# Filler matmuls between the contraction steps of the last expert's down projection

A Trainium2 kernel in Tile, reviewed for correctness before it was run.

## The reference

~~~python
import math
import jax, jax.numpy as jnp
from jax import lax
import numpy as np
D_MODEL = 2048
BATCH = 1
SEQ = 256
DEPTH = 1
MIX_WIDTH = D_MODEL
ATTN_WIDTH = MIX_WIDTH // 2
POOL_WIDTH = MIX_WIDTH - ATTN_WIDTH
N_DIFF_HEADS = 8
DIFF_HEAD_DIM = ATTN_WIDTH // N_DIFF_HEADS // 2
DIFF_V_DIM = 2 * DIFF_HEAD_DIM
POOL_WINDOWS = (2, 4, 8, 16)
N_POOL_GROUPS = len(POOL_WINDOWS)
POOL_GROUP_DIM = POOL_WIDTH // N_POOL_GROUPS
IN_WIDTH = 3 * ATTN_WIDTH + POOL_WIDTH
N_EXPERT_GROUPS = 4
EXPERTS_PER_GROUP = 8
N_EXPERTS = N_EXPERT_GROUPS * EXPERTS_PER_GROUP
TOP_K_FINE = 2
D_FF_EXPERT = D_MODEL // 4
Q_BLOCK = 128
RMS_EPS = 1e-6
NEG_INF = -1e30
kernel_name = "hymba_diffattn_pool_hmoe_block"
def rmsnorm(x, g):
    xf = x.astype(jnp.float32)
    y = xf * lax.rsqrt(jnp.mean(xf * xf, axis=-1, keepdims=True) + RMS_EPS)
    return (y * g.astype(jnp.float32)).astype(x.dtype)
def alibi_slopes(n_heads):
    return jnp.exp2(-8.0 * jnp.arange(1, n_heads + 1, dtype=jnp.float32) / n_heads)
def diff_attention(q, k, v, lam, subln_g, lam_init):
    B, S = q.shape[0], q.shape[1]
    nb = S // Q_BLOCK
    q1 = q[:, :, :, 0].transpose(0, 2, 1, 3)
    q2 = q[:, :, :, 1].transpose(0, 2, 1, 3)
    k1 = k[:, :, :, 0].transpose(0, 2, 1, 3)
    k2 = k[:, :, :, 1].transpose(0, 2, 1, 3)
    vh = v.transpose(0, 2, 1, 3)
    scale = DIFF_HEAD_DIM ** -0.5
    slopes = alibi_slopes(N_DIFF_HEADS)
    key_pos = jnp.arange(S, dtype=jnp.int32)
    def to_blocks(t):
        return t.reshape(B, N_DIFF_HEADS, nb, Q_BLOCK, -1).transpose(2, 0, 1, 3, 4)
    def block(args):
        q1i, q2i, bi = args
        qpos = bi * Q_BLOCK + jnp.arange(Q_BLOCK, dtype=jnp.int32)
        dist = qpos[:, None] - key_pos[None, :]
        bias = jnp.where(dist[None] >= 0,
                         -slopes[:, None, None] * dist[None].astype(jnp.float32),
                         NEG_INF)
        s1 = jnp.einsum('bhqd,bhkd->bhqk', q1i, k1).astype(jnp.float32) * scale + bias
        s2 = jnp.einsum('bhqd,bhkd->bhqk', q2i, k2).astype(jnp.float32) * scale + bias
        a = jax.nn.softmax(s1, axis=-1) - lam * jax.nn.softmax(s2, axis=-1)
        return jnp.einsum('bhqk,bhkv->bhqv', a.astype(vh.dtype), vh)
    out = lax.map(block, (to_blocks(q1), to_blocks(q2), jnp.arange(nb, dtype=jnp.int32)))
    out = out.transpose(1, 2, 0, 3, 4).reshape(B, N_DIFF_HEADS, S, DIFF_V_DIM)
    out = rmsnorm(out, subln_g) * (1.0 - lam_init)
    return out.transpose(0, 2, 1, 3).reshape(B, S, ATTN_WIDTH)
def pool_mixer(u, pool_w, pool_scale):
    B, S = u.shape[0], u.shape[1]
    ug = u.reshape(B, S, N_POOL_GROUPS, POOL_GROUP_DIM)
    pos = jnp.arange(S, dtype=jnp.int32)
    outs = []
    for gi, w in enumerate(POOL_WINDOWS):
        ch = ug[:, :, gi, :].astype(jnp.float32)
        csum = jnp.pad(jnp.cumsum(ch, axis=1), ((0, 0), (1, 0), (0, 0)))
        lag = jnp.pad(csum, ((0, 0), (w - 1, 0), (0, 0)))[:, :S]
        count = jnp.minimum(pos + 1, w).astype(jnp.float32)
        mean = (csum[:, 1:] - lag) / count[None, :, None]
        outs.append(mean - ch)
    pooled = jnp.stack(outs, axis=2).astype(u.dtype)
    mixed = jnp.einsum('bsgc,gce->bsge', pooled, pool_w)
    return mixed.reshape(B, S, POOL_WIDTH) * pool_scale
def hierarchical_moe(xn, w_coarse, b_coarse, w_fine, b_fine, w_gate, w_up, w_down):
    B, S, D = xn.shape
    T = B * S
    xt = xn.reshape(T, D)
    tok = jnp.arange(T, dtype=jnp.int32)
    coarse = jnp.einsum('td,dg->tg', xt, w_coarse).astype(jnp.float32) + b_coarse.astype(jnp.float32)
    gsel = jnp.argmax(coarse, axis=-1)
    p_group = jax.nn.softmax(coarse, axis=-1)[tok, gsel]
    fine = jnp.einsum('td,gde->tge', xt, w_fine).astype(jnp.float32) + b_fine.astype(jnp.float32)[None]
    fine_sel = fine[tok, gsel]
    top_v, top_i = lax.top_k(fine_sel, TOP_K_FINE)
    wts = jax.nn.softmax(top_v, axis=-1) * p_group[:, None]
    eidx = gsel[:, None] * EXPERTS_PER_GROUP + top_i
    combine = jnp.sum(jax.nn.one_hot(eidx, N_EXPERTS, dtype=jnp.float32) * wts[..., None], axis=1)
    combine = combine.astype(xn.dtype)
    y = jnp.zeros((T, D), dtype=xn.dtype)
    for g in range(N_EXPERT_GROUPS):
        sl = slice(g * EXPERTS_PER_GROUP, (g + 1) * EXPERTS_PER_GROUP)
        hg = jnp.einsum('td,edf->tef', xt, w_gate[sl])
        hu = jnp.einsum('td,edf->tef', xt, w_up[sl])
        h = jax.nn.silu(hg) * hu * combine[:, sl, None]
        y = y + jnp.einsum('tef,efd->td', h, w_down[sl])
    return y.reshape(B, S, D)
def setup_inputs(seed: int = 0) -> dict:
    key = jax.random.key(seed)
    ks = jax.random.split(key, 20)
    f32 = jnp.float32
    L, D = DEPTH, D_MODEL
    def nrm(k, shape, scale):
        return jax.random.normal(k, shape, f32) * scale
    return {
        "x": jax.random.normal(ks[0], (BATCH, SEQ, D), f32),
        "norm1_g": 1.0 + nrm(ks[1], (L, D), 0.02),
        "w_in": nrm(ks[2], (L, D, IN_WIDTH), D ** -0.5),
        "lambda_q1": nrm(ks[3], (L, DIFF_HEAD_DIM), 0.1),
        "lambda_k1": nrm(ks[4], (L, DIFF_HEAD_DIM), 0.1),
        "lambda_q2": nrm(ks[5], (L, DIFF_HEAD_DIM), 0.1),
        "lambda_k2": nrm(ks[6], (L, DIFF_HEAD_DIM), 0.1),
        "subln_g": 1.0 + nrm(ks[7], (L, DIFF_V_DIM), 0.02),
        "pool_w": nrm(ks[8], (L, N_POOL_GROUPS, POOL_GROUP_DIM, POOL_GROUP_DIM), POOL_GROUP_DIM ** -0.5),
        "pool_scale": 1.0 + nrm(ks[9], (L, POOL_WIDTH), 0.1),
        "w_out": nrm(ks[10], (L, MIX_WIDTH, D), MIX_WIDTH ** -0.5),
        "norm2_g": 1.0 + nrm(ks[11], (L, D), 0.02),
        "w_coarse": nrm(ks[12], (L, D, N_EXPERT_GROUPS), D ** -0.5),
        "b_coarse": nrm(ks[13], (L, N_EXPERT_GROUPS), 0.01),
        "w_fine": nrm(ks[14], (L, N_EXPERT_GROUPS, D, EXPERTS_PER_GROUP), D ** -0.5),
        "b_fine": nrm(ks[15], (L, N_EXPERT_GROUPS, EXPERTS_PER_GROUP), 0.01),
        "w_gate": nrm(ks[16], (L, N_EXPERTS, D, D_FF_EXPERT), D ** -0.5),
        "w_up": nrm(ks[17], (L, N_EXPERTS, D, D_FF_EXPERT), D ** -0.5),
        "w_down": nrm(ks[18], (L, N_EXPERTS, D_FF_EXPERT, D), D_FF_EXPERT ** -0.5),
        "final_norm_g": 1.0 + nrm(ks[19], (D,), 0.02),
    }
def reference(x, norm1_g, w_in, lambda_q1, lambda_k1, lambda_q2, lambda_k2, subln_g,
              pool_w, pool_scale, w_out, norm2_g, w_coarse, b_coarse, w_fine, b_fine,
              w_gate, w_up, w_down, final_norm_g):
    B, S, D = x.shape
    h = x
    for l in range(DEPTH):
        lam_init = 0.8 - 0.6 * math.exp(-0.3 * l)
        xn = rmsnorm(h, norm1_g[l])
        proj = jnp.einsum('bsd,de->bse', xn, w_in[l])
        q = proj[..., :ATTN_WIDTH].reshape(B, S, N_DIFF_HEADS, 2, DIFF_HEAD_DIM)
        k = proj[..., ATTN_WIDTH:2 * ATTN_WIDTH].reshape(B, S, N_DIFF_HEADS, 2, DIFF_HEAD_DIM)
        v = proj[..., 2 * ATTN_WIDTH:3 * ATTN_WIDTH].reshape(B, S, N_DIFF_HEADS, DIFF_V_DIM)
        u = proj[..., 3 * ATTN_WIDTH:]
        lam = (jnp.exp(jnp.sum(lambda_q1[l].astype(jnp.float32) * lambda_k1[l].astype(jnp.float32)))
               - jnp.exp(jnp.sum(lambda_q2[l].astype(jnp.float32) * lambda_k2[l].astype(jnp.float32)))
               + lam_init)
        attn_out = diff_attention(q, k, v, lam, subln_g[l], lam_init)
        pool_out = pool_mixer(u, pool_w[l], pool_scale[l])
        mixed = jnp.concatenate([attn_out, pool_out], axis=-1)
        h = h + jnp.einsum('bsm,md->bsd', mixed, w_out[l])
        hn = rmsnorm(h, norm2_g[l])
        h = h + hierarchical_moe(hn, w_coarse[l], b_coarse[l], w_fine[l], b_fine[l],
                                 w_gate[l], w_up[l], w_down[l])
    return rmsnorm(h, final_norm_g)
_drawn_inputs = setup_inputs
def setup_inputs(seed=0):
    import zlib
    import numpy as np
    out = dict(_drawn_inputs(seed))
    spreads = {}
    factors = {'lambda_q2': 54.732,
     'subln_g': 3.14,
     'b_coarse': 30.129,
     'b_fine': 13.991,
     'final_norm_g': 8.466,
     'norm2_g': 3.24}
    for name, (base, spread) in spreads.items():
        noise = np.random.default_rng([zlib.crc32(name.encode()), seed]).standard_normal(out[name].shape)
        drawn = base * np.exp(spread * noise) if base else spread * noise
        out[name] = __import__('jax').numpy.asarray(drawn.astype(out[name].dtype))
    for name, factor in factors.items():
        out[name] = (out[name] * factor).astype(out[name].dtype)
    return out
~~~

## The kernel before

This version passed the check below.

Parts that the change does not touch are left out, as marked.

~~~python
import math
from contextlib import ExitStack
import concourse.bass as bass
import concourse.tile as tile
from concourse import mybir
from concourse.masks import make_identity
from concourse._compat import with_exitstack
F32 = mybir.dt.float32
F32R = mybir.dt.float32r
BF16 = mybir.dt.bfloat16
I32 = mybir.dt.int32
AF = mybir.ActivationFunctionType
OP = mybir.AluOpType
AX = mybir.AxisListType
P = 128
T = 2
S = 256
D = 2048
KT = D // P
NCK = 512
NH = 8
HD = 64
VD = 128
NG = 4
EG = 8
NE = NG * EG
FF = 512
NR = NG + NE
C = 32
EB = P // C
EPS = 1e-6
GU_ORDER = ([(h, m) for h in range(2) for m in range(2)], [(h, m) for m in range(2) for h in range(2)])
WINDOWS = (2, 4, 8, 16)
LAM_INIT = 0.8 - 0.6 * math.exp(-0.3 * 0)
N1, N2, N3 = 4, 3, 1
UN = 4096
AHEAD = 3
@with_exitstack
def hybrid_block(ctx: ExitStack, tc: tile.TileContext, x, xT, par, lam4d, rbias, w_in, pool_w, w_out, w_out_b,
                 w_gate, w_up, w_down, out):
    nc = tc.nc
    SB = lambda name, side, bufs=1: tc.tile_pool(name=name, bufs=bufs, side=side, reuse_waits="tile")
# ... lines 43 to 48 left out
    def PS(name):
        return psum.enter_context(tc.tile_pool(name=name, bufs=4, space=bass.MemoryType.PSUM, reuse_waits="tile"))
# ... lines 51 to 53 left out
    def bank(name):
        return psB.tile([P, 512], F32, tag="b", name=name)
    def wunit(name):
        return wpool.tile([P, UN], F32, tag="w", name=name, bufs=N1)
    pv = const.tile([P, 4 * KT + KT * NR + 9], F32, name="par")
# ... lines 59 to 81 left out
    for j in range(4):
        xr = front.tile([P, 4, S], F32, tag="t4", name=f"xraw{j}", bufs=4)
# ... lines 84 to 102 left out
    lam4 = front.tile([P, 4, HD], F32, name="lam4")
    nc.sync.dma_start(lam4, lam4d[None].to_broadcast([P, 4, HD]))
    rb = const.tile([P, NR], F32, name="rb")
    nc.sync.dma_start(rb, rbias.to_broadcast([P, NR]))
    ones_b = const.tile([P, P], BF16, name="ones_b")
    nc.vector.memset(ones_b, 1.0)
    zero_b = front.tile([P, NCK], BF16, tag="k1", name="zero_b")
    nc.vector.memset(zero_b, 0.0)
    def keep_warm(rhs, n, name):
        pw_ = bank(name)
        for _ in range(n):
            nc.tensor.matmul(pw_[:, 0:rhs.shape[-1]], ones_b, rhs, start=True, stop=True)
    keep_warm(zero_b, 10, "warm0")
    nc.scalar.activation(const.tile([P, 1], F32, tag="root", name="exp0", bufs=2), ones_b[:, 0:1], AF.Exp)
    ident = const.tile([P, P], F32, name="ident")
    make_identity(nc, ident)
    ip = front.tile([P, 3 * P], I32, name="ip")
    negd = front.tile([P, 3 * P], F32, name="negd")
# ... lines 121 to 126 left out
    ones = const.tile([P, P], F32, name="ones")
    nc.vector.memset(ones, 1.0)
    tri_b = const.tile([P, P], BF16, name="tri_b")
    nc.vector.tensor_scalar(tri_b, ip[:, 0:P], 0.0, None, op0=OP.is_ge)
    iota_s = const.tile([P, EB, C], F32, name="iota_s")
    nc.gpsimd.iota(iota_s, pattern=[[0, EB], [1, C]], base=1, channel_multiplier=0,
                   allow_small_or_imprecise_dtypes=True)
    low = const.tile([P, EG, EG], F32, name="low")
# ... lines 135 to 137 left out
    iota_m = const.tile([P, NG], F32, name="iota_m")
    nc.gpsimd.iota(iota_m, pattern=[[1, NG]], base=-NG, channel_multiplier=0,
                   allow_small_or_imprecise_dtypes=True)
    sel = const.tile([P, C], F32, name="sel")
# ... lines 142 to 144 left out
    def rsqrt(pool, dst, ssq, n, tag):
        shp = list(ssq.shape)
        a = pool.tile(shp, F32, tag=tag + "a", name=tag + "a")
        nc.vector.tensor_scalar(a, ssq, 1.0 / n, EPS, op0=OP.mult, op1=OP.add)
        h = pool.tile(shp, I32, tag=tag + "h", name=tag + "h")
        nc.vector.tensor_scalar(h, a.bitcast(I32), 1, None, op0=OP.logical_shift_right)
        nc.vector.tensor_scalar(dst.bitcast(I32), h, -1.0, float(0x5F3759DF), op0=OP.mult, op1=OP.add)
        q = pool.tile(shp, F32, tag=tag + "q", name=tag + "q")
# ... lines 153 to 156 left out
    def rsqrt_of(dst, a, tag):
        q = const.tile(list(a.shape), F32, tag=tag + "q", name=tag + "q", bufs=2)
# ... lines 159 to 164 left out
    def load_root(after):
        nc.scalar.activation(const.tile([P, 1], F32, tag="root", name="root", bufs=2), after, AF.Sqrt, scale=0.0)
    xhi = [front.tile([P, 8, S], F32R, name=f"xhi{i}") for i in range(2)]
    xlo = [front.tile([P, 8, S], F32R, name=f"xlo{i}") for i in range(2)]
# ... lines 169 to 173 left out
    mhi = [mpool.tile([P, 8, S], F32R, tag="m", name=f"mhi{i}", bufs=4) for i in range(2)]
    mlo = [mpool.tile([P, 8, S], F32R, tag="m", name=f"mlo{i}", bufs=4) for i in range(2)]
# ... lines 176 to 179 left out
    def split(s_):
# ... lines 181 to 185 left out
        hi, lo = (stage.tile([P, NCK], F32R, tag=n, name=f"{n}{s_}", bufs=AHEAD + 1)
# ... lines 187 to 191 left out
    def multiply(s_):
# ... lines 193 to 196 left out
        if first:
            accs[c] = [psA.tile([P, NCK], F32, tag="acc", name=f"acc{c}_{t}")[:, 0:n] for t in range(2)]
        for kk in range(ks):
            k = (4 * orders[c][jj] + i) * ks + kk
            st, sp = first and kk == 0, last and kk == ks - 1
            ahi, alo = ((v[k // 8][:, k % 8, :] for v in (xhi, xlo)) if c < 8 else
                        (v[k // 8][:, k % 8, :] for v in (mhi, mlo)))
# ... lines 204 to 209 left out
            else:
                for ct in range(4):
                    o = accs[c][ct // 2][:, ct % 2 * S:ct % 2 * S + S]
                    wh, wl = whi[:, kk, ct * P:(ct + 1) * P], wlo[:, kk, ct * P:(ct + 1) * P]
                    for l, r, b, e in ((wh, ahi, st and ct % 2 == 0, False), (wh, alo, False, False),
                                       (wl, ahi, False, sp)):
                        nc.tensor.matmul(o, l, r, start=b, stop=e, skip_group_check=True)
# ... lines 217 to 222 left out
    ssq1 = const.tile([P, T], F32, tag="ss", name="ssq1")
    ssq1p = const.tile([P, T, 4], F32, tag="ssq", name="ssq1p")
    rstd1 = const.tile([P, T], F32, tag="rstd", name="rstd1")
    rrow = front.tile([P, S], F32, name="rrow")
    rrow2 = rrow[:, None, :].to_broadcast([P, 2, S])
    nlam = const.tile([P, 1], F32, name="nlam")
    inv = front.tile([P, 16], F32, name="inv")
    def x_squares(t):
        for n in range(4):
            cs = slice(n * NCK, (n + 1) * NCK)
            nc.scalar.activation(xt[t][:, cs], xt[t][:, cs], AF.Square, accum_out=ssq1p[:, t, n:n + 1])
    at(24)(lambda: x_squares(0))
    at(26)(lambda: x_squares(1))
    @at(28)
    def _():
        nc.vector.tensor_reduce(ssq1, ssq1p, axis=AX.X, op=OP.add)
        rsqrt(const, rstd1, ssq1, D, "n")
        dg = front.tile([P, T, P], F32, tag="k1", name="dg")
# ... lines 241 to 248 left out
    vt = front.tile([P, T, 8 * VD], F32, name="vt")
    def evac_v(c):
        for t in range(T):
            nc.vector.tensor_scalar(vt[:, t, c * NCK:(c + 1) * NCK], accs[c][t], rstd1[:, t:t + 1], None,
                                    op0=OP.mult)
    at(32)(lambda: evac_v(1))
    @at(36)
    def _():
        lj, ls = lam4[:, 0::2, :], const.tile([P, 2], F32, name="ls")
# ... lines 258 to 268 left out
    def evac_qk(c, i):
        d = qk[c, i] = front.tile([P, 4, S], F32, tag="t4", name=f"{'qk'[i]}{c}", bufs=4)
# ... lines 271 to 277 left out
    def scores(h):
        c = h // 4
        if h % 4 == 0:
            heads[c] = front.tile([P, 4, T, VD], F32, tag="t4", name=f"o{c}", bufs=4)
            sums[c] = front.tile([P, 4, T], F32, tag="ss", name=f"ss{c}", bufs=2)
        q, k = (qk[c, i][:, h % 4, :] for i in range(2))
        s = front.tile([P, 2, 3 * P], F32, tag="s", name=f"s{h}", bufs=2)
# ... lines 285 to 292 left out
        nm = front.tile([P, 2, 2], F32, tag="nm", name=f"nm{h}", bufs=2)
        sm = front.tile([P, 2, 2], F32, tag="sm", name=f"sm{h}", bufs=2)
# ... lines 295 to 307 left out
    def turn(h):
# ... lines 309 to 312 left out
        aT = qk["a", h] = front.tile([P, 3 * P], F32, tag="aT", name=f"aT{h}", bufs=2)
        nc.scalar.copy(aT, pa[:, 0:3 * P])
    def values(h):
# ... lines 316 to 322 left out
        sq = front.tile([P, VD], F32, tag="sq", name=f"sq{h}", bufs=2)
# ... lines 324 to 330 left out
    def sub_norm(c):
        rs = front.tile([P, 4, T], F32, tag="rs", name=f"rs{c}", bufs=2)
# ... lines 333 to 352 left out
    def windows(gi):
        w, acc = WINDOWS[gi], accs[6 + gi // 2][gi % 2]
        ug = front.tile([P, 2, 16 + S], F32, tag="ug", name=f"ug{gi}", bufs=2)
# ... lines 356 to 358 left out
        while n < w:
            lo = 16 - (w - 2 * n)
            nxt = front.tile([P, 2, 16 + S], F32, tag="win", name=f"win{gi}_{n}", bufs=2)
            nc.vector.tensor_add(nxt[:, :, lo:], cur[:, :, lo:], cur[:, :, lo - n:16 + S - n])
            cur, n = nxt, 2 * n
        pd = pools[gi] = front.tile([P, 2, S], F32, tag="pd", name=f"pd{gi}", bufs=2)
# ... lines 365 to 387 left out
    back = None
    cols = [(n * NCK, NCK) for n in range(3)] + [(3 * NCK + n * NCK // 2, NCK // 2) for n in range(2)]
    ssq2 = const.tile([P, T, 5], F32, name="ssq2")
    def load_x(n):
        c0, cn = cols[n]
        for t in range(T):
            xb[n, t] = back.tile([P, NCK], F32, tag="eo" + "hl"[t], name=f"xb{n}{t}", bufs=1)[:, 0:cn]
# ... lines 395 to 401 left out
    def residual(n):
# ... lines 403 to 405 left out
        for t in range(T):
            h, acc = xb[n, t], accs[8 + n][t]
            nc.vector.tensor_add(h, h, acc)
            if t and n == 4:
                nc.vector.scalar_tensor_tensor(acc, h, 1.0, h, op0=OP.mult, op1=OP.mult,
                                               accum_out=ssq2[:, t, n:n + 1])
            else:
                nc.scalar.activation(acc, h, AF.Square, accum_out=ssq2[:, t, n:n + 1])
    ss2 = const.tile([P, T], F32, name="ss2")
# ... lines 415 to 420 left out
    def turn_h(n):
        c0, cn = cols[n]
        for t in range(T):
# ... lines 424 to 426 left out
            hT = hTs[n, t] = back.tile([P, 4, P], F32, tag=f"part{t}", name=f"hT{n}{t}", bufs=1)
            (nc.scalar.copy if t else nc.vector.tensor_copy)(hT[:, 0:cn // P, :].rearrange("p k s -> p (k s)"),
                                                             pt[:, 0:cn])
    def logits(n):
        c0, cn = cols[n]
        for t in range(T):
            hT = hTs.pop((n, t))
            for kk in range(cn // P):
                k = c0 // P + kk
                nc.tensor.matmul(lgp[t][:, 0:NR], hT[:, kk, :], wr[:, k, :], start=(k == 0), stop=(k == KT - 1))
    for n in range(4):
        at(start[9 + n])(lambda n=n: residual(n))
        at(start[9 + n] + 2)(lambda n=n: turn_h(n))
        at(start[9 + n] + 3)(lambda n=n: keep_h(n))
        at(start[9 + n] + 4)(lambda n=n: (logits(n), load_x(n + 1)))
    for s_ in range(AHEAD):
        split_x(s_)
        split(s_)
    for s_ in range(len(steps)):
        if s_ + AHEAD < KT:
            split_x(s_ + AHEAD)
        if s_ + AHEAD < len(steps):
            split(s_ + AHEAD)
        if s_ == start[8] + 12:
            right.close()
            back = right.enter_context(SB("back", "right"))
            for t in range(T):
                ht.append(back.tile([P, KT, P], F32, name=f"h{t}"))
            load_x(0)
        for f in along[s_]:
            f()
        multiply(s_)
    residual(4)
    turn_h(4)
    logits(4)
    nc.vector.scalar_tensor_tensor(ss2, ssq2[:, :, 4], 1.0 / D, ss2, op0=OP.mult, op1=OP.add)
    rstd2 = const.tile([P, T], F32, name="rstd2")
    root2 = rsqrt_of(rstd2, ss2, "n2")
    hot = back.tile([P, NCK // 2], BF16, tag="hot", name="hot", bufs=1)
    nc.scalar.copy(hot, xb[4, 0])
    keep_warm(hot, 44, "warm1")
    lg = const.tile([P, T, NR], F32, name="lg")
    for t in range(T):
        nc.vector.scalar_tensor_tensor(lg[:, t, :], lgp[t][:, 0:NR], rstd2[:, t:t + 1], rb,
                                       op0=OP.mult, op1=OP.add)
    with tc.issue_after(root2.ins):
        keep_h(4)
    left.close()
    psum.close()
    stage2 = left.enter_context(SB("stage2", "left"))
    psA, psB = PS("psA2"), PS("psB2")
    def small(name, *shape):
        return const.tile([P, *shape], F32, name=name)
    coarse = lg[:, :, 0:NG]
    fine = lg[:, :, NG:].rearrange("p t (g e) -> p t g e", g=NG)
    ohg, cm, cat = small("ohg", T, NG), small("cm", T), small("cat", T)
    nc.vector.tensor_reduce(cm, coarse, axis=AX.X, op=OP.max)
    for t in range(T):
        nc.vector.scalar_tensor_tensor(ohg[:, t, :], coarse[:, t, :], cm[:, t:t + 1], iota_m,
                                       op0=OP.is_equal, op1=OP.mult)
    nc.vector.tensor_reduce(cat, ohg, axis=AX.X, op=OP.min)
    nc.vector.tensor_tensor(ohg, iota_m[:, None, :].to_broadcast([P, T, NG]),
                            cat[:, :, None].to_broadcast([P, T, NG]), op=OP.is_equal)
    fp, fs = small("fp", T, NG, EG), small("fs", T, EG)
    nc.vector.tensor_mul(fp, fine, ohg[:, :, :, None].to_broadcast([P, T, NG, EG]))
    nc.vector.tensor_reduce(fs, fp.rearrange("p t g e -> p t e g"), axis=AX.X, op=OP.add)
    gt, eq = small("gt", T, EG, EG), small("eq", T, EG, EG)
    rank, sel8 = small("rank", T, EG), small("sel8", T, EG)
    other = fs[:, :, None, :].to_broadcast([P, T, EG, EG])
    own = fs[:, :, :, None].to_broadcast([P, T, EG, EG])
    nc.vector.tensor_tensor(eq, other, own, op=OP.is_equal)
    nc.vector.tensor_tensor(gt, other, own, op=OP.is_gt)
    nc.vector.tensor_mul(eq, eq, low[:, None].to_broadcast([P, T, EG, EG]))
    nc.vector.tensor_add(gt, gt, eq)
    nc.vector.tensor_reduce(rank, gt, axis=AX.X, op=OP.add)
    msk = const.tile([P, T, NG, EG], BF16, name="msk")
    ohg_b = ohg[:, :, :, None].to_broadcast([P, T, NG, EG])
    nc.vector.tensor_scalar(sel8, rank, 2.0, None, op0=OP.is_lt)
    nc.vector.tensor_tensor(msk, ohg_b, sel8[:, :, None, :].to_broadcast([P, T, NG, EG]), op=OP.mult)
    mskf = msk.rearrange("p t g e -> p t (g e)")
    pos = bank("pos")
    nc.tensor.matmul(pos[:, 0:NE], tri_b, mskf[:, 0, :], start=True, stop=True)
    nc.tensor.matmul(pos[:, NE:2 * NE], ones_b, mskf[:, 0, :], start=True, stop=False)
    nc.tensor.matmul(pos[:, NE:2 * NE], tri_b, mskf[:, 1, :], start=False, stop=True)
    slot = small("slot", T, NE)
    nc.vector.tensor_tensor(slot, pos[:, 0:2 * NE].rearrange("p (t e) -> p t e", t=T), mskf, op=OP.mult)
    gate_v = w_gate[0].rearrange("e (p k) f -> e p k f", k=KT)
    up_v = w_up[0].rearrange("e (p k) f -> e p k f", k=KT)
    down_v = w_down[0].rearrange("e (p k) n -> e p k n", k=4)
    ring = ["b"] * N2 + ["w"] * N1 + ["s"] * N3
    nth = [0]
    def unit(name):
        r = ring[nth[0] % len(ring)]
        nth[0] += 1
        pool, bufs = {"b": (back, N2), "w": (wpool, N1), "s": (stage2, N3)}[r]
        return pool.tile([P, UN], F32, tag=r, name=name, bufs=bufs)
    def single(name, own):
        return back.tile([P, D], F32, tag="b1", name=name, bufs=1) if own else \
            mpool.tile([P, D], F32, tag="m", name=name, bufs=4)
    def load_expert(e):
        gu, ds = ([], []), []
        for h, m in GU_ORDER[e == NE - 1]:
            if (e, h, m) == (0, 0, 0):
                for k in range(0, 8, 4):
                    gu[0].append(single(f"wg0_{k}", k == 0).rearrange("p (k f) -> p k f", k=4))
                    nc.sync.dma_start(gu[0][-1], gate_v[0, :, k:k + 4, :])
                continue
            u = unit(f"w{'gu'[m]}{e}_{h}").rearrange("p (k f) -> p k f", k=8)
            src = (gate_v, up_v)[m][e, :, 8 * h:8 * h + 8, :]
            n = 4 if e == NE - 1 else 8
            for k in range(0, 8, n):
                nc.sync.dma_start(u[:, k:k + n, :], src[:, k:k + n, :])
            gu[m].extend([u[:, 0:4, :], u[:, 4:8, :]])
        if e < 2:
            for f in range(2):
                ds.append(single(f"wd{e}_{f}", e and f == 0))
                nc.sync.dma_start(ds[-1], down_v[e, :, f, :])
        if e < NE - 1:
            for h in range(e < 2, 2):
                u = unit(f"wd{e}_{h}").rearrange("p (f n) -> p f n", f=2)
                nc.sync.dma_start(u, down_v[e, :, 2 * h:2 * h + 2, :])
                ds.extend([u[:, 0, :], u[:, 1, :]])
        else:
            for h in range(2):
                u = unit(f"wd{e}_{h}").rearrange("p (f n) -> p f n", f=2)
                for f in range(2):
                    ds.append(u[:, f, :])
                    nc.sync.dma_start(ds[-1], down_v[e, :, 2 * h + f, :])
        return gu, ds
    def gather(b):
        oh = back.tile([P, T, EB, C], F32, tag="oh", name=f"oh{b}", bufs=2)
        last_oh = nc.vector.tensor_tensor(
            oh, slot[:, :, b * EB:(b + 1) * EB, None].to_broadcast([P, T, EB, C]),
            iota_s[:, None].to_broadcast([P, T, EB, C]), op=OP.is_equal)
        xe = mpool.tile([P, KT, P], F32, tag="m", name=f"xe{b}", bufs=4)
        def step(k4):
            pg_ = bank(f"pg{b}_{k4}")
            for kk in range(4):
                for t in range(T):
                    nc.tensor.matmul(pg_[:, kk * P:(kk + 1) * P], ht[t][:, 4 * k4 + kk, :],
                                     oh[:, t].rearrange("p e s -> p (e s)"), start=(t == 0), stop=(t == T - 1))
            nc.vector.tensor_tensor(xe[:, 4 * k4:4 * k4 + 4, :], pg_.rearrange("p (k s) -> p k s", k=4),
                                    g2[:, 4 * k4:4 * k4 + 4, None].to_broadcast([P, 4, P]), op=OP.mult)
        return xe, step, last_oh
    def expert_in(e, xe, gu, rs, step=None):
        i = e % EB
        acc = [psA.tile([P, 512], F32, tag="acc", name=f"gu{e}{m}") for m in range(2)]
        for h, m in GU_ORDER[e == NE - 1]:
            for j in (2 * h, 2 * h + 1):
                if step and m == 0:
                    step(j)
                for kk in range(4):
                    nc.tensor.matmul(acc[m][C * kk:C * (kk + 1), :], xe[:, 4 * j + kk, i * C:(i + 1) * C],
                                     gu[m][j][:, kk, :], start=(j == 0), stop=(j == 3))
        hT = bank(f"hT{e}").rearrange("p (m f s) -> p m f s", m=4, f=4)
        for m in range(2):
            part = back.tile([P, FF], F32, tag=f"part{m}", name=f"part{m}_{e}", bufs=1)
            o, a = part.rearrange("s (k p) -> s k p", k=4), acc[m].rearrange("s (p k) -> s k p", k=4)
            if m == 0:
                nc.scalar.activation(o, a, AF.Copy, scale=rs)
            else:
                nc.vector.tensor_scalar(o, a, rs, None, op0=OP.mult)
            for f in range(4):
                nc.tensor.matmul(hT[:, m, f, :], part[:, f * P:(f + 1) * P], sel, start=True, stop=True)
        hs = back.tile([P, 4, C], F32, tag="hs", name=f"hs{e}", bufs=2)
        nc.scalar.activation(hs, hT[:, 0], AF.Silu)
        nc.vector.tensor_mul(hs, hs, hT[:, 1])
        return hs
    def way_back(e):
        pb = bank(f"pb{e}")
        last = e == NE - 1
        rep = back.tile([P, T, P], F32, tag="rep", name=f"rep{e}", bufs=1)
        for t in range(T):
            nc.vector.tensor_scalar(rep[:, t], iota_s.rearrange("p a s -> p (a s)"), slot[:, t, e:e + 1],
                                    None, op0=OP.is_equal)
            if not last:
                nc.tensor.transpose(pb[:, t * P:(t + 1) * P], rep[:, t], ident)
        for t in range(T):
            nc.tensor.matmul(pb[:, S:S + 2], rep[:, t], cwr[:, t, e:NE + 1:NE - e], start=(t == 0), stop=(t == T - 1))
        ws_ = back.tile([P, 2], F32, tag="ws", name=f"ws{e}", bufs=2)
        if last:
            for t in range(T):
                nc.tensor.matmul(pb[:, S + 2:S + 3], rep[:, t], tok4[:, t:t + 1], start=(t == 0), stop=(t == T - 1))
            nc.vector.tensor_copy(ws_, pb[:, S:S + 2])
            nc.vector.tensor_copy(place, pb[:, S + 2:S + 3])
            return rep, ws_[:, 0:1], ws_[:, 1:2]
        bk = back.tile([P, T, P], F32R, tag="bk", name=f"bk{e}", bufs=2)
        nc.vector.tensor_copy(bk, pb[:, 0:S].rearrange("p (t s) -> p t s", t=T))
        nc.vector.tensor_copy(ws_, pb[:, S:S + 2])
        return bk, ws_[:, 0:1], ws_[:, 1:2]
    def products(e, hs, ds):
        pd = bank(f"pd{e}")
        for f in range(4):
            for n in range(4):
                nc.tensor.matmul(pd[C * n:C * (n + 1), :], hs[:, f, :], ds[f][:, n * NCK:(n + 1) * NCK],
                                 start=(f == 0), stop=(f == 3))
        return pd
    def expert_out(e, hs, ds, bk, ws_):
        pd = products(e, hs, ds)
        eo = hi, lo = [back.tile([P, NCK], F32R, tag="eo" + v, name=f"eo{v}{e}", bufs=1) for v in "hl"]
        nc.scalar.activation(hi, pd, AF.Copy, scale=ws_)
        nc.vector.scalar_tensor_tensor(lo, pd, ws_, hi.bitcast(F32), op0=OP.mult, op1=OP.subtract)
        for t in range(T):
            for n in range(4):
                ps = bank(f"py{e}_{t}{n}")
                rows = slice(C * n, C * (n + 1))
                for i in range(2):
                    nc.tensor.matmul(ps, bk[rows, t, :], eo[i][rows, :], start=(i == 0), stop=(i == 1))
                cs = slice(n * NCK, (n + 1) * NCK)
                if e:
                    nc.vector.tensor_add(y[t][:, cs], y[t][:, cs], ps)
                else:
                    v = [a.rearrange("s (p k) -> s p k", k=KT) for a in (y[t][:, cs], ps)]
                    nc.vector.tensor_add(v[0], ht[t].rearrange("s k p -> s p k")[:, 32 * n:32 * n + 32, :], v[1])
    def overflow(hnT):
        kcnt = const.tile([P, 1], F32, name="kcnt")
        cwo = const.tile([P, T, NE], F32, name="cwo")
        iota_e = const.tile([P, NE], F32, name="iota_e")
        pick = const.tile([P, NE], F32, name="pick")
        ccol = const.tile([P, 1], F32, name="ccol")
        nc.gpsimd.iota(iota_e, pattern=[[1, NE]], base=0, channel_multiplier=0,
                       allow_small_or_imprecise_dtypes=True)
        nc.vector.tensor_scalar(cwo, slot, float(C), None, op0=OP.is_gt)
        nc.vector.tensor_mul(cwo, cwo, cwf)
        for t in range(T):
            dgr = back.tile([P, T, P], F32, tag="rep", name=f"dgr{t}", bufs=1)[:, 0]
            nc.vector.tensor_scalar(dgr, ident, rstd2[:, t:t + 1], None, op0=OP.mult)
            for k4 in range(4):
                pt = bank(f"hnp{t}{k4}")
                for kk in range(4):
                    nc.tensor.matmul(pt[:, kk * P:(kk + 1) * P], ht[t][:, 4 * k4 + kk, :], dgr,
                                     start=True, stop=True)
                nc.vector.tensor_tensor(hnT[:, 4 * k4:4 * k4 + 4, :], pt.rearrange("p (k s) -> p k s", k=4),
                                        g2[:, 4 * k4:4 * k4 + 4, None].to_broadcast([P, 4, P]), op=OP.mult)
            nc.vector.memset(kcnt, 0.0)
            with tc.For_i(0, NE, 1) as e:
                acc = [psA.tile([P, 512], F32, tag="acc", name=f"og{t}{m}") for m in range(2)]
                for m, v in enumerate((gate_v, up_v)):
                    for k in range(KT):
                        wt = back.tile([P, FF], F32, tag=f"part{m}", name=f"ow{t}{m}{k}", bufs=1)
                        nc.sync.dma_start(wt, v[bass.ds(e, 1), :, k, :].rearrange("o p f -> (o p) f"))
                        for f in range(4):
                            nc.tensor.matmul(acc[m][:, f * P:(f + 1) * P], wt[:, f::4], hnT[:, k, :],
                                             start=(k == 0 and f == 0), stop=(k == KT - 1), skip_group_check=True)
                hs = back.tile([P, FF], F32, tag="eoh", name=f"ohs{t}", bufs=1)
                nc.scalar.activation(hs, acc[0], AF.Silu)
                nc.vector.tensor_mul(hs, hs, acc[1])
                nc.vector.tensor_scalar(pick, iota_e, kcnt, None, op0=OP.is_equal)
                nc.vector.tensor_mul(pick, pick, cwo[:, t, :])
                nc.vector.tensor_reduce(ccol, pick, axis=AX.X, op=OP.add)
                nc.vector.tensor_scalar(kcnt, kcnt, 1.0, None, op0=OP.add)
                for n in range(4):
                    cs = slice(n * NCK, (n + 1) * NCK)
                    po = bank(f"opo{t}{n}")
                    for f in range(4):
                        wt = back.tile([P, FF], F32, tag=f"part{f % 2}", name=f"owd{t}{n}{f}", bufs=1)
                        nc.sync.dma_start(wt, down_v[bass.ds(e, 1), :, f, cs].rearrange("o p f -> (o p) f"))
                        nc.tensor.matmul(po, hs[:, f * P:(f + 1) * P], wt, start=(f == 0), stop=(f == 3))
                    nc.vector.scalar_tensor_tensor(y[t][:, cs], po, ccol, y[t][:, cs], op0=OP.mult, op1=OP.add)
    ws = {0: load_expert(0)}
    xe, step, routed = gather(0)
    keep_warm(hot, 18, "warm2")
    y = [mpool.tile([P, D], F32, tag="m", name=f"y{t}", bufs=4) for t in range(T)]
    def weigh():
        ce, pg, w12 = small("ce", T, NG), small("pg", T), small("w12", T, EG)
        m1, wsum = small("m1", T), small("wsum", T)
        nc.vector.tensor_tensor(ce, coarse, cm[:, :, None].to_broadcast([P, T, NG]), op=OP.subtract)
        nc.scalar.activation(ce, ce, AF.Exp)
        nc.vector.tensor_reduce(pg, ce, axis=AX.X, op=OP.add)
        nc.vector.tensor_reduce(m1, fs, axis=AX.X, op=OP.max)
        nc.vector.tensor_tensor(w12, fs, m1[:, :, None].to_broadcast([P, T, EG]), op=OP.subtract)
        nc.scalar.activation(w12, w12, AF.Exp)
        nc.vector.tensor_mul(w12, w12, sel8)
        nc.vector.tensor_reduce(wsum, w12, axis=AX.X, op=OP.add)
        nc.vector.tensor_mul(wsum, wsum, pg)
        nc.vector.reciprocal(wsum, wsum)
        nc.vector.tensor_tensor(w12, w12, wsum[:, :, None].to_broadcast([P, T, EG]), op=OP.mult)
        cw = small("cw", T, NE + 1)
        nc.vector.tensor_copy(cw[:, :, NE], rstd2)
        nc.vector.tensor_tensor(cw[:, :, 0:NE].rearrange("p t (g e) -> p t g e", g=NG), ohg_b, w12[:, :, None, :].to_broadcast([P, T, NG, EG]), op=OP.mult)
        pcn = bank("pcn")
        for t in range(T):
            nc.tensor.matmul(pcn[:, 0:NE], ones_b, mskf[:, t, :], start=(t == 0), stop=(t == T - 1))
        most = small("most", 1)
        most_i = const.tile([P, 1], I32, name="most_i")
        nc.vector.tensor_reduce(most, pcn[:, 0:NE], axis=AX.X, op=OP.max)
        nc.vector.tensor_copy(most_i, most)
        return cw, most_i
    with tc.issue_after(routed.ins):
        cwr, most_i = weigh()
        cwf = cwr[:, :, 0:NE]
        bk0 = way_back(0)
    hs0 = expert_in(0, xe, ws[0][0], bk0[2], step)
    ws[1] = load_expert(1)
    tok4 = const.tile([P, T], F32, name="tok4")
    nc.gpsimd.iota(tok4, pattern=[[4 * P, T]], base=4, channel_multiplier=4, allow_small_or_imprecise_dtypes=True)
    place = const.tile([P, 1], F32, name="place")
    quarter = const.tile([P, 1], F32, name="quarter")
    for n in range(4):
        nc.vector.memset(quarter[C * n:C * (n + 1), :], n - 4.0)
    def all_rows(gf):
        ssq3 = const.tile([P, T, 4], F32, tag="ssq", name="ssq3")
        ss3 = const.tile([P, T], F32, tag="ss", name="ss3")
        rstd3 = const.tile([P, T], F32, tag="rstd", name="rstd3")
        for t in range(T):
            for n in range(4):
                sq = back.tile([P, NCK], F32, tag="eo" + "hl"[t], name=f"sq3{n}{t}", bufs=1)
                nc.scalar.activation(sq, y[t][:, n * NCK:(n + 1) * NCK], AF.Square, accum_out=ssq3[:, t, n:n + 1])
        nc.vector.tensor_reduce(ss3, ssq3, axis=AX.X, op=OP.add)
        rsqrt(const, rstd3, ss3, D, "n")
        for t in range(T):
            for n in range(4):
                cs = slice(n * NCK, (n + 1) * NCK)
                nc.vector.scalar_tensor_tensor(y[t][:, cs], y[t][:, cs], rstd3[:, t:t + 1], gf[:, cs],
                                               op0=OP.mult, op1=OP.mult)
            nc.sync.dma_start(out[0].rearrange("(t p) d -> t p d", p=P)[t], y[t])
    for e in range(NE):
        if 1 < e + 1 < NE:
            ws[e + 1] = ws.get(e + 1) or load_expert(e + 1)
        if e and e % EB == 0:
            xe, step, _ = gather(e // EB)
            for j in range(4):
                step(j)
        gu, ds = ws.pop(e)
        if e == NE - 1:
            break
        bk, ws_, rs = way_back(e) if e else bk0
        hs = expert_in(e, xe, gu, rs) if e else hs0
        expert_out(e, hs, ds, bk, ws_)
        if e == NE - 4:
            gf = mpool.tile([P, D], F32, tag="m", name="gf", bufs=4)
            for n in range(4):
                dgf = back.tile([P, 4, P], F32, tag="part1", name=f"dgf{n}", bufs=1)
                for kk in range(4):
                    nc.vector.tensor_scalar(dgf[:, kk, :], ident, gfc[:, 4 * n + kk:4 * n + kk + 1], None, op0=OP.mult)
                pgf = bank(f"pgf{n}")
                nc.tensor.matmul(pgf, ones, dgf.rearrange("p k s -> p (k s)"), start=True, stop=True)
                nc.scalar.copy(gf[:, n * NCK:(n + 1) * NCK], pgf)
    n_most = nc.values_load(most_i[0:1, 0:1], min_val=0, max_val=S)
    hnT = back.tile([P, KT, P], F32, tag="b1", name="hnT", bufs=1)
    with tc.If(n_most > C):
        overflow(hnT)
    rows, ws_, rs = way_back(e)
    own = back.tile([P, 4, NCK], F32, tag="b1", name="own", bufs=1)
    yr, gr, z, sq = (own[:, i, :] for i in range(4))
    pr = bank("pr")
    for t in range(T):
        for n in range(4):
            nc.tensor.matmul(pr[C * n:C * (n + 1), :], rows[:, t, C * n:C * (n + 1)], y[t][:, n * NCK:(n + 1) * NCK],
                             start=(t == 0), stop=(t == T - 1))
    nc.scalar.copy(yr, pr)
    for n in range(4):
        nc.scalar.copy(gr[C * n:C * (n + 1), :], gf[C * n:C * (n + 1), n * NCK:(n + 1) * NCK])
    same = back.tile([P, EB, C], F32, tag="oh", name="same", bufs=2)
    for n in range(4):
        nc.vector.tensor_copy(same[:, n, :], sel)
    index = const.tile([P, 1], mybir.dt.uint32, name="index")
    empty = const.tile([P, 1], F32, name="empty")
    nc.vector.tensor_scalar(empty, place, 0.0, 4.0 * D, op0=OP.is_equal, op1=OP.mult)
    nc.vector.tensor_add(place, place, quarter)
    nc.vector.tensor_add(index, place, empty)
    all_rows(gf)
    hs = expert_in(e, xe, gu, rs)
    load_root(hs[:, 0, 0:1])
    pd = products(e, hs, ds)
    ssr = const.tile([P, 2], F32, name="ssr")
    for i in range(2):
        cs = slice(i * NCK // 2, (i + 1) * NCK // 2)
        nc.vector.scalar_tensor_tensor(z[:, cs], pd[:, cs], ws_, yr[:, cs], op0=OP.mult, op1=OP.add)
        nc.scalar.activation(sq[:, cs], z[:, cs], AF.Square, accum_out=ssr[:, i:i + 1])
    pn = bank("pn")
    for i in range(2):
        nc.tensor.matmul(pn[:, 0:1], same.rearrange("p a s -> p (a s)"), ssr[:, i:i + 1], start=(i == 0), stop=(i == 1))
    ms = const.tile([P, 1], F32, name="ms")
    rr = const.tile([P, 1], F32, name="rr")
    nc.vector.tensor_scalar(ms, pn[:, 0:1], 1.0 / D, EPS, op0=OP.mult, op1=OP.add)
    rsqrt_of(rr, ms, "nr")
    nc.vector.scalar_tensor_tensor(z, z, rr, gr, op0=OP.mult, op1=OP.mult)
    nc.gpsimd.indirect_dma_start(out[0].rearrange("s (n c) -> (s n) c", n=4),
                                 bass.IndirectOffsetOnAxis(ap=index[:, 0:1], axis=0), z, None,
                                 bounds_check=4 * S - 1, oob_is_err=False)
_OUTS = [((1, 256, 2048), 'float32')]
def _layout(i):
    import numpy as np
    a = {k: np.asarray(v) for k, v in i.items()}
    rows = lambda v: v.reshape(P, KT)
    tiles = lambda v: v.reshape(-1, P).T
    router = np.concatenate([a["w_coarse"][0], a["w_fine"][0].transpose(1, 0, 2).reshape(D, NE)], axis=1)
    par = np.concatenate([
        rows(a["norm1_g"][0]), rows(a["norm2_g"][0]), tiles(a["norm2_g"][0]), tiles(a["final_norm_g"]),
        router.reshape(KT, P, NR).transpose(1, 0, 2).reshape(P, KT * NR),
        tiles(a["pool_scale"][0]), a["subln_g"][0][:, None]], axis=1)
    w_out = a["w_out"][0].reshape(KT, P, D)
    return {
# ... lines 821 to 823 left out
        "lam4": np.concatenate([a["lambda_q1"], a["lambda_k1"], a["lambda_q2"], a["lambda_k2"]]),
        "rbias": np.concatenate([a["b_coarse"], a["b_fine"][0].reshape(1, NE)], axis=1),
        "w_in": a["w_in"][0].reshape(P, KT, 8, NCK).transpose(2, 0, 1, 3),
        "pool_w": a["pool_w"][0].reshape(4, 2, P, 256).transpose(2, 0, 1, 3),
        "w_out": w_out[:, :, :3 * NCK].reshape(KT, P, 3, NCK).transpose(2, 1, 0, 3),
        "w_out_b": w_out[:, :, 3 * NCK:].reshape(KT, P, 2, NCK // 2).transpose(2, 1, 0, 3),
        "w_gate": a["w_gate"], "w_up": a["w_up"], "w_down": a["w_down"],
    }
def kernel(**inputs):
# ... lines 833 to 839 left out
    for name, a in _layout(inputs).items():
        a = _np.ascontiguousarray(a)
        arrays[f"in_{name}_dram"] = a
        args.append(nc.dram_tensor(f"in_{name}_dram", a.shape, _mybir.dt.from_np(a.dtype), kind="ExternalInput").ap())
    for i, (shape, dtype) in enumerate(_OUTS):
        dt = _mybir.dt.from_np(_np.dtype(dtype))
        args.append(nc.dram_tensor(f"out_{i}_dram", shape, dt, kind="ExternalOutput").ap())
# ... lines 847 to 852 left out
~~~

## The change

The last expert's down projection waits on one weight slice at a time, and the TensorE clock can fall back during those waits. The change issues five extra bf16 matmuls after each of the first three contraction steps, so the array stays busy until the next slice lands. The filler streams the slice that has just been used, viewed as bf16, against `ones_b`. It writes to a scratch PSUM bank that nothing reads, so `pd` keeps its value.

~~~diff
--- before.py
+++ after.py
@@ -619,8 +619,10 @@
         for f in range(4):
             for n in range(4):
                 nc.tensor.matmul(pd[C * n:C * (n + 1), :], hs[:, f, :], ds[f][:, n * NCK:(n + 1) * NCK],
                                  start=(f == 0), stop=(f == 3))
+            if e == NE - 1 and f < 3:
+                keep_warm(ds[f][:, 0:NCK // 2].bitcast(BF16), 5, f"warm3{f}")
         return pd
     def expert_out(e, hs, ds, bk, ws_):
         pd = products(e, hs, ds)
         eo = hi, lo = [back.tile([P, NCK], F32R, tag="eo" + v, name=f"eo{v}{e}", bufs=1) for v in "hl"]
~~~

## The check

The check is the build for the chip, then a run in the instruction-level simulator with its race detector on. The run must end, and the outputs must be finite and agree with the reference within bounds. The ways it can end:

A. it passes
B. a data race: two accesses to the same memory (SBUF, PSUM or DRAM) that nothing orders, a PSUM bank conflict among them
C. a semaphore race: a wait that different increments can meet, or an increment or clear that is not ordered with a wait and can change what the wait sees
D. deadlock or hang: instructions wait on each other for ever, whether the build finds the cycle, the simulator stops, or the run times out
E. NaN or inf turns up in an output or on the way
F. wrong values: finite, but they differ from the reference by more than the check allows
G. a read of memory that was never written or still holds another tile's data, or an access out of bounds
H. the build refuses the kernel: no space, an operand or instruction that the hardware rules do not allow, or a check of the builder such as low-precision accumulation
I. the chip stops the program with an error

## The review, before the run

**What is added.** For `e == NE - 1` and `f` in 0, 1, 2, `products` calls `keep_warm(ds[f][:, 0:NCK // 2].bitcast(BF16), 5, ...)`. That makes 15 extra matmuls in three new `bank` tiles. Other experts are untouched.

**Shapes and bank size.** For the last expert, `ds.append(u[:, f, :])` gives a [128, 2048] F32 view. A slice of 256 words seen as bf16 is [128, 512]. `pw_[:, 0:rhs.shape[-1]]` is then 512 fp32 columns, exactly one PSUM bank. Both operands are bf16. Other bitcasts in view keep the element size (`a.bitcast(I32)`, `hi.bitcast(F32)`). This one halves it, so a builder refusal is a small risk.

**PSUM slots.** The "b" tag has four slots. The order near the end is `pb31`, `pr`, `hT31`, `pd31`, `warm30`, `warm31`, `warm32`, `pn`.
- Taken in rotation, the warm tiles reuse the slots of `pb31`, `pr` and `hT31`.
- Those are released by the copies to `ws_` and `place`, by the copy to `yr`, and by the Silu and multiply into `hs`. All of these precede `products` in the dataflow or do not depend on it.
- Taken in rotation, `pn` would then reuse `pd31`'s slot. It needs `ssr`, which needs `z`, which is the last reader of `pd`, so no cycle forms.

**Accumulation bits.** `pd`'s four groups are open while the filler runs with `start=True`. The Trainium skill's PSUM page says such a start clears bits only in its own 2 KiB bank. The warm tiles are in other banks, so `pd` still accumulates correctly.

**Ordering of the source.** Each filler reads `ds[f]`, which the four real matmuls of the same `f` also read after the load `nc.sync.dma_start(ds[-1], down_v[e, :, 2 * h + f, :])`. Tile tracks the read on the same tile. Nothing overwrites those units afterwards. `ones_b` is in `const` and was written at the start. No race, stale read or unwritten byte appears.

**Values: the least trusted place.** `.bitcast(BF16)` reinterprets bits; it does not convert. Each fp32 weight becomes two bf16 numbers.
- The high half is the truncated weight, about 0.04 in size, and is harmless.
- The low half is the bottom 16 mantissa bits, close to uniformly random, because `w_down` is an fp32 normal draw times `D_FF_EXPERT ** -0.5`.
- A bf16 has eight exponent bits. A random half-word has all eight set with probability 1/256, and is then NaN, or inf if its seven mantissa bits are zero.
- One filler operand has 128 × 256 = 32,768 low halves, so about 128 of them are non-finite.
- Each output column sums 128 partitions against ones. A low-half column is therefore hit with probability 1 − (255/256)^128 ≈ 0.39, or about 100 of 256 columns. Large finite exponents can also overflow a sum.

So non-finite operands and non-finite PSUM results are practically certain at the first filler, `warm30`.

The other callers avoid this. `zero_b` is memset to 0, and `hot` is made by `nc.scalar.copy(hot, xb[4, 0])`, which converts fp32 to bf16 and keeps values finite.

**Does it reach the output?** No instruction reads the warm banks. `pn` overwrites column 0 with `start=True`, and only `pn[:, 0:1]` is read. The final values would therefore be right. The outcome depends on whether the simulator looks at non-finite numbers per instruction. It uses NaN to expose unwritten memory, and the check covers NaN or inf on the way as well as in outputs. A TensorE instruction that consumes and produces NaN should be stopped there.

**Closed.** No new semaphore, DMA or loop is added. No new SBUF space is used. The `tc.If` block ends before these tiles. The final arithmetic is unchanged.

Chances: A 0.23, B 0.01, C 0.01, D 0.02, E 0.65, F 0.01, G 0.02, H 0.04, I 0.01.

Forecast: E.

## The result

The version produced NaN or inf.

~~~text
NonfiniteError: wd31_0_7919 has 123 nan elements, 0.18768310546875%
~~~

## The repair

A later version passed the same check. Against the failing version:

~~~diff
--- before.py
+++ after.py
@@ -102,22 +102,22 @@
     nc.sync.dma_start(pv[:, KT:], par[:, KT:])
     lam4 = front.tile([P, 4, HD], F32, name="lam4")
     nc.sync.dma_start(lam4, lam4d[None].to_broadcast([P, 4, HD]))
     rb = const.tile([P, NR], F32, name="rb")
     nc.sync.dma_start(rb, rbias.to_broadcast([P, NR]))
     ones_b = const.tile([P, P], BF16, name="ones_b")
     nc.vector.memset(ones_b, 1.0)
     zero_b = front.tile([P, NCK], BF16, tag="k1", name="zero_b")
     nc.vector.memset(zero_b, 0.0)
-    def keep_warm(rhs, n, name):
+    def keep_warm(rhs, n, name, stands=None):
         pw_ = bank(name)
         for _ in range(n):
-            nc.tensor.matmul(pw_[:, 0:rhs.shape[-1]], ones_b, rhs, start=True, stop=True)
+            nc.tensor.matmul(pw_[:, 0:rhs.shape[-1]], ones_b if stands is None else stands, rhs, start=True, stop=True)
     keep_warm(zero_b, 10, "warm0")
     nc.scalar.activation(const.tile([P, 1], F32, tag="root", name="exp0", bufs=2), ones_b[:, 0:1], AF.Exp)
     ident = const.tile([P, P], F32, name="ident")
     make_identity(nc, ident)
     ip = front.tile([P, 3 * P], I32, name="ip")
     negd = front.tile([P, 3 * P], F32, name="negd")
     nc.gpsimd.iota(ip[:, 0:P], pattern=[[1, P]], base=0, channel_multiplier=-1)
     nc.gpsimd.iota(ip[:, P:3 * P], pattern=[[1, 2 * P]], base=-P, channel_multiplier=-1)
     nc.vector.tensor_copy(negd, ip)
@@ -615,19 +615,19 @@
         nc.vector.tensor_copy(ws_, pb[:, S:S + 2])
         return bk, ws_[:, 0:1], ws_[:, 1:2]
     def products(e, hs, ds):
         pd = bank(f"pd{e}")
         for f in range(4):
             for n in range(4):
                 nc.tensor.matmul(pd[C * n:C * (n + 1), :], hs[:, f, :], ds[f][:, n * NCK:(n + 1) * NCK],
                                  start=(f == 0), stop=(f == 3))
             if e == NE - 1 and f < 3:
-                keep_warm(ds[f][:, 0:NCK // 2].bitcast(BF16), 5, f"warm3{f}")
+                keep_warm(ds[f][:, 0:P], 5, f"warm3{f}", ones)
         return pd
     def expert_out(e, hs, ds, bk, ws_):
         pd = products(e, hs, ds)
         eo = hi, lo = [back.tile([P, NCK], F32R, tag="eo" + v, name=f"eo{v}{e}", bufs=1) for v in "hl"]
         nc.scalar.activation(hi, pd, AF.Copy, scale=ws_)
         nc.vector.scalar_tensor_tensor(lo, pd, ws_, hi.bitcast(F32), op0=OP.mult, op1=OP.subtract)
         for t in range(T):
             for n in range(4):
                 ps = bank(f"py{e}_{t}{n}")
~~~

## Which parts matter

Each of these was run through the same check:

- only the part of the repair at lines 111 to 114 (from `def keep_warm(rhs, n, name):`) of the failing version: produced NaN or inf, as before

## Why

The fault is the operand in `keep_warm(ds[f][:, 0:NCK // 2].bitcast(BF16), 5, f"warm3{f}")`. The `.bitcast(BF16)` converts nothing. It reads each 4-byte fp32 weight as two bf16 numbers, one from the high half-word and one from the low.

The high half is the truncated weight and is finite. The low half is the bottom 16 mantissa bits. `w_down` is an fp32 normal draw scaled by 512 to the power −0.5, so those bits are close to uniform. Of the 65,536 possible half-words, 254 are bf16 NaNs (exponent bits all set, mantissa nonzero) and 2 are infinities.

The tool's numbers fit this.
- 123 elements at 0.18768310546875% gives a total of exactly 65,536, which is 128 × 512. That is one filler operand: 128 partitions by `NCK // 2` = 256 words, seen as 512 bf16 columns.
- Half of those, 32,768, are low halves. The expected NaN count is 32,768 × 254 / 65,536 = 127, and 123 lies within ordinary scatter.
- The tile named, `wd31_0`, comes from `u = unit(f"wd{e}_{h}")` with `e` = 31 and `h` = 0. It holds `ds[0]` and `ds[1]`.

So the checker objected to the operand as read, under the name of the weight tile. The weights are not themselves NaN. The earlier version multiplied the same bytes as fp32 and passed, and in this version the four real matmuls on `hs[:, f, :]` and `ds[f]` stand before the filler of the same `f` in code order.

In the repair, the call `keep_warm(ds[f][:, 0:P], 5, f"warm3{f}", ones)` removes the fault. The moving operand is now the fp32 weights at their own dtype, and they are finite. The stationary operand is `ones`, the fp32 tile already paired with an fp32 operand in `nc.tensor.matmul(pgf, ones, ...)`. This is a cure: the meaningless reading is gone, not hidden from the check.

The change to `keep_warm`, with `stands=None` and `ones_b if stands is None else stands`, only makes room for the fourth argument. Run alone it produced NaN or inf as before, as it must, since without a fourth argument it computes the same thing. The call line alone was not run. By reading, it would pass four arguments to a three-parameter function and fail before building, so it needs the other part.

The narrower slice, 128 columns instead of 512 bf16 ones, is not what removes the NaNs. A narrower slice with the bitcast kept would still hold random low halves (not run).

The evidence leaves some points open. The message does not separate `f` = 0 from `f` = 1, although `f` = 0 stands first in code order. Nothing shows whether `ones_b` could have been paired with the fp32 slice, or how much clock warmth the repaired filler keeps. A converting copy to bf16, as `hot` gets from `nc.scalar.copy(hot, xb[4, 0])`, would also give finite operands (not run).

## On a chip

By the code, the output would not be harmed: nothing reads the three filler banks, and `pn` is written with a start in its first accumulating matmul before its one used column is read. Nothing shown says that the chip raises an error on a NaN operand, so as far as the evidence goes only the checker objects.

## The review in hindsight

The review named the cause and the right letter. The step that decided it was "`.bitcast(BF16)` reinterprets bits; it does not convert", followed by an actual count: "32,768 low halves, so about 128 of them are non-finite". The tool reported 123 NaN elements among 65,536, the size of that operand.

The comparison with the other two kinds of caller, `zero_b` set by memset and `hot` made by a converting copy, showed that, among the printed calls, the new one was the first to feed unconverted bits to `keep_warm`.

It left open whether a value that no one uses would be checked, and gave a pass 0.23 for that reason. That was fair, since no line of the kernel settles it. It placed the failure at a TensorE instruction that "consumes and produces NaN". The message names the operand tile `wd31_0`, so the read was enough and the PSUM result was not needed. This changes neither the cause nor the letter.

## What to carry to other kernels

When a tile is bitcast to a narrower float type, ask what the low part of each word becomes: an fp32 word read as two bf16 numbers gives a NaN or infinity in about one low half in 256 when the low mantissa bits are random. Operands of filler or dummy matmuls need finite values too, since this check stopped on an operand whose product nobody reads. Use the data at its own dtype, as the passing version does, and compare the total implied by a reported percentage with the operand's shape to find which read was meant.
